# A change to a kernel

A Trainium2 kernel in raw Bass. Each change is traced through the code before it is run; then its result is given, and at the end why.

## The inputs

From the reference program:

~~~python
D_MODEL = 1024
BATCH = 1
SEQ = 1024
DEPTH = 1
PLE_DIM = 256
N_HEADS = 16
N_KV_HEADS = 2
HEAD_DIM = 64
GROUP = N_HEADS // N_KV_HEADS
ATTN_WIDTH = N_HEADS * HEAD_DIM
KV_WIDTH = N_KV_HEADS * HEAD_DIM
CONV_WIDTH = D_MODEL
CONV_KERNEL = 31
WINDOW = 128
BLOCK = 128
ROPE_DIM = HEAD_DIM // 4
ROPE_THETA = 500000.0
N_BRANCH = 2
EPS = 1e-6
MAX_POS_OFFSET = 1024
COL_SIZES = (CONV_WIDTH, CONV_WIDTH, CONV_WIDTH,
             ATTN_WIDTH, KV_WIDTH, KV_WIDTH, ATTN_WIDTH,
             D_MODEL, D_MODEL)
IN_WIDTH = sum(COL_SIZES)
kernel_name = "hybrid_conformer_conv_swa_sink_gated_merge"
_drawn_inputs = setup_inputs
def setup_inputs(seed: int = 0) -> dict:
    key = jax.random.key(seed)
    ks = jax.random.split(key, 20)
    f32 = jnp.float32
    x = jax.random.normal(ks[0], (BATCH, SEQ, D_MODEL), f32)
    p = jax.random.normal(ks[1], (DEPTH, BATCH, SEQ, PLE_DIM), f32)
    offsets = jax.random.randint(ks[2], (BATCH, 1), 0, MAX_POS_OFFSET, dtype=jnp.int32)
    positions = offsets + jnp.arange(SEQ, dtype=jnp.int32)[None, :]
    w_in = jax.random.normal(ks[3], (DEPTH, D_MODEL, IN_WIDTH), f32) * D_MODEL ** -0.5
    ln_pre = 1.0 + 0.05 * jax.random.normal(ks[4], (DEPTH, D_MODEL), f32)
    ln_post = 1.0 + 0.05 * jax.random.normal(ks[5], (DEPTH, D_MODEL), f32)
    w_dw = jax.random.normal(ks[6], (DEPTH, CONV_KERNEL, CONV_WIDTH), f32) * CONV_KERNEL ** -0.5
    b_dw = 0.02 * jax.random.normal(ks[7], (DEPTH, CONV_WIDTH), f32)
    conv_ln_g = 1.0 + 0.05 * jax.random.normal(ks[8], (DEPTH, CONV_WIDTH), f32)
    conv_ln_b = 0.02 * jax.random.normal(ks[9], (DEPTH, CONV_WIDTH), f32)
    w_pw = jax.random.normal(ks[10], (DEPTH, CONV_WIDTH, CONV_WIDTH), f32) * CONV_WIDTH ** -0.5
    sinks = 0.5 * jax.random.normal(ks[11], (DEPTH, N_HEADS), f32)
    w_br_conv = jax.random.normal(ks[12], (DEPTH, CONV_WIDTH, D_MODEL), f32) * CONV_WIDTH ** -0.5
    w_br_attn = jax.random.normal(ks[13], (DEPTH, ATTN_WIDTH, D_MODEL), f32) * ATTN_WIDTH ** -0.5
    w_out = jax.random.normal(ks[14], (DEPTH, D_MODEL, D_MODEL), f32) * D_MODEL ** -0.5
    w_ple_gate = jax.random.normal(ks[15], (DEPTH, D_MODEL, D_MODEL), f32) * D_MODEL ** -0.5
    w_ple_proj = jax.random.normal(ks[16], (DEPTH, PLE_DIM, D_MODEL), f32) * PLE_DIM ** -0.5
    return {"x": x, "p": p, "positions": positions, "w_in": w_in, "ln_pre": ln_pre,
            "ln_post": ln_post, "w_dw": w_dw, "b_dw": b_dw, "conv_ln_g": conv_ln_g,
            "conv_ln_b": conv_ln_b, "w_pw": w_pw, "sinks": sinks, "w_br_conv": w_br_conv,
            "w_br_attn": w_br_attn, "w_out": w_out, "w_ple_gate": w_ple_gate,
            "w_ple_proj": w_ple_proj}
def setup_inputs(seed=0):
    import zlib
    import numpy as np
    out = dict(_drawn_inputs(seed))
    spreads = {}
    factors = {'conv_ln_b': 4.323, 'sinks': 8.0}
    for name, (base, spread) in spreads.items():
        noise = np.random.default_rng([zlib.crc32(name.encode()), seed]).standard_normal(out[name].shape)
        drawn = base * np.exp(spread * noise) if base else spread * noise
        out[name] = __import__('jax').numpy.asarray(drawn.astype(out[name].dtype))
    for name, factor in factors.items():
        out[name] = (out[name] * factor).astype(out[name].dtype)
    return out
~~~

## The kernel

This version passes the check below. Parts that the changes do not touch are left out, as marked.

~~~python
from contextlib import ExitStack
import concourse.bass as bass
from concourse import mybir
F32 = mybir.dt.float32
F32R = mybir.dt.float32r
I32 = mybir.dt.int32
U32 = mybir.dt.uint32
ALU = mybir.AluOpType
ACT = mybir.ActivationFunctionType
AX_X = mybir.AxisListType.X
P = 128
D = 1024
S = 1024
KT = D // P
HALF = 512
PLE_KT = 2
TAPS = 31
PAD = TAPS - 1
HEADS = 16
NB = S // P
HD = 64
# ... lines 22 to 28 left out
Q0 = 34
C0 = 42
D0 = 50
E0 = 58
F0 = 66
G0 = 74
H0 = 82
I0 = 98
TILES = 114
WTILES = 98
PLE_STEPS = 2
COL = {name: 8 * j for j, name in enumerate(("ln_pre", "ln_post", "ln_g", "ln_b", "b_dw"))}
COL_TAPS = 40
COL_INV = COL_TAPS + KT * TAPS
COL_SGN = COL_INV + 1
NCOL = COL_SGN + 1
def build(nc, dram):
    with ExitStack() as ctx:
        def sem(name):
            return ctx.enter_context(nc.semaphore(name))
        KB = 1024
        start = (nc.sbuf_base + 31) // 32 * 32
        RA, RB, RC, RD, RE = (start + 32 * KB * j for j in range(5))
        W = start + 160 * KB
        G = W + 24 * KB
        def at(name, shape, dt, offset):
            return nc.alloc_sbuf_tensor_at(name, [P] + shape, dt, offset=offset)
        h_hi = at("h_hi", [KT, S], F32R, RA)
        h_lo = at("h_lo", [KT, S], F32R, RB)
        ple_out = at("ple_out", [KT, S], F32, RB)
        conv = at("conv", [KT, S], F32, RC)
        qo = at("qo", [KT, S], F32, RD)
# ... lines 61 to 68 stand in the diff
        sin_t = at("sin_t", [S], F32, RE + 16 * KB)
        rtmp = at("rtmp", [S], F32, RE + 20 * KB)
        v_t = at("v_t", [S], F32, RE + 24 * KB)
        k_raw = at("k_raw", [S], F32, RE + 28 * KB)
# ... lines 73 to 77 left out
        o_hi = at("o_hi", [KT, S], F32R, RE)
        o_lo = at("o_lo", [KT, S], F32R, RD)
        merged = at("merged", [KT, S], F32, RA)
        c_hi = at("c_hi", [KT, S], F32R, RB)
        c_lo = at("c_lo", [KT, S], F32R, RC)
# ... lines 83 to 88 left out
        x1_lo = at("x1_lo", [KT, S], F32R, RD)
        result = at("result", [KT, S], F32, RA)
        w_raw = at("w_raw", [2, KT * P], F32, W)
        w_hi = at("w_hi", [2, KT * P], F32R, W + 8 * KB)
# ... lines 93 to 98 stand in the diff
        work = at("work", [S], F32, G + 12 * KB)
        square = at("square", [HALF], F32, G + 14 * KB)
        q_blk = at("q_blk", [KT, P], F32, G + 12 * KB)
        sums = at("sums", [S], F32, G + 16 * KB)
        ident = at("ident", [P], F32, G + 20 * KB)
        ones = at("ones", [P], F32, G + 20 * KB + 512)
        upper = at("upper", [P], F32, G + 21 * KB)
        upper_q = at("upper_q", [P], F32, G + 21 * KB + 512)
        cols = at("cols", [NCOL], F32, G + 22 * KB)
# ... lines 108 to 113 left out
        half_g, half_b, mean_sq, rstd, expo = (names[n] for n in ("half_g", "half_b", "mean_sq", "rstd", "expo"))
        sinks, smax, nmax, esink, denom, rden = (names[n] for n in ("sinks", "smax", "nmax", "esink", "denom", "rden"))
        assert small <= nc.sbuf_usable_end
        psg = ctx.enter_context(nc.psum_tensor("psg", [P, 2, S], F32))
        psb = ctx.enter_context(nc.psum_tensor("psb", [P, 4, HALF], F32))
# ... lines 119 to 123 left out
        w_hi_ready = sem("w_hi_ready")
        w_lo_ready = sem("w_lo_ready")
        tile_done = sem("tile_done")
        ps_free = [sem("ps_free0"), sem("ps_free1")]
        spilled = [sem("spilled0"), sem("spilled1")]
        ple_spilled = [sem(f"ple_spilled{k}") for k in range(KT)]
        gate_loaded = [sem("gate_loaded0"), sem("gate_loaded1")]
        tanh_ready = sem("tanh_ready")
        gated = sem("gated")
        vec = sem("vec")
        pool_own = sem("pool_own")
        sq_made = sem("sq_made")
# ... lines 136 to 143 left out
        var_summed = sem("var_summed")
# ... lines 145 to 148 left out
        bcast_done = sem("bcast_done")
        full_ready = sem("full_ready")
        hi_ready = sem("hi_ready")
        lo_ready = sem("lo_ready")
        conv_done = sem("conv_done")
        csum_done = sem("csum_done")
# ... lines 155 to 158 left out
        mean_done = sem("mean_done")
        centred = sem("centred")
        qk_raw = sem("qk_raw")
        rope_done = sem("rope_done")
# ... lines 163 to 172 left out
        pt_ready = sem("pt_ready")
        pv_done = sem("pv_done")
        o_ready = sem("o_ready")
        ln_scaled = sem("ln_scaled")
        ln_tanh = sem("ln_tanh")
        ln_full = sem("ln_full")
# ... lines 179 to 183 left out
        banks01 = psb[:, 0:2, :].rearrange("p b s -> p (b s)")
        def score_banks(gp):
            return psb[:, 2 * (gp % 2):2 * (gp % 2) + 2, :].rearrange("p b (h k) -> p (b h) k", h=2)
        def col(name, k):
            return cols[:, k + COL[name]:k + COL[name] + 1]
        class Chain:
            def __init__(self, eng, s):
                self.eng, self.s, self.base, self.n = eng, s, 0, 0
            def step(self, ins):
                ins.then_inc(self.s, 1)
                self.n += 1
            def wait(self):
                self.eng.wait_ge(self.s, self.base + self.n)
            def enter(self, i, per, first=0):
                self.before, self.per = self.base + self.n, per
                self.base, self.n = (i - first) * per + self.before, 0
            def leave(self, times):
                assert self.n == self.per, (self.n, self.per)
# ... lines 202 to 207 stand in the diff
            def load_weights(step, slot, need=None):
                if need is not None:
                    sp.wait_ge(w_lo_ready, need)
                sp.dma_start(w_raw[:, slot, :], WALL[:, step, :]).then_inc(w_loaded[slot], 16)
# ... lines 212 to 214 left out
            for k in range(3):
                sp.dma_start(conv[:, k, :], XT[:, k, :]).then_inc(x_loaded[k], 16)
            load_weights(1, 1)
            for k in range(3, KT):
                sp.dma_start(conv[:, k, :], XT[:, k, :]).then_inc(x_loaded[k], 16)
# ... lines 220 to 239 left out
        def _(pe):
# ... lines 241 to 254 left out
            def first_pair():
                order = [(0, 0)] + [(slot, k - slot) for k in range(1, KT - 2) for slot in range(2)]
                order += [(0, KT - 2), (0, KT - 1)] + [(1, k) for k in range(KT - 3, KT)]
                for slot, k in order:
# ... lines 259 to 263 left out
                    for n, (w, r) in enumerate(((w_hi, h_hi), (w_lo, h_hi), (w_hi, h_lo))):
                        for h in range(2):
                            mm = nc.tensor.matmul(psg[:, slot, h * HALF:(h + 1) * HALF], w[:, slot, k * P:(k + 1) * P],
# ... lines 267 to 270 left out
            def tile(a2, j, rhs_hi, rhs_lo, ready=None, halves=(0, 1), beside=None):
                pe.wait_ge(w_lo_ready, a2 * 2 + (j + PLE_STEPS + 1))
                pe.wait_ge(ps_free[j], a2 + 4)
                product(j, rhs_hi, rhs_lo, ready, wslot=j, halves=halves, beside=beside)
            def pairs(first, last, rhs_hi, rhs_lo, ready=None, halves=(0, 1)):
                with pe.Fori(first // 2, last // 2) as i:
                    tile(i, 0, rhs_hi, rhs_lo, ready, halves)
                    tile(i, 1, rhs_hi, rhs_lo, None, halves)
            def norm_pair(first, rhs_hi, rhs_lo, ready, half, n):
# ... lines 280 to 287 left out
                tile(first // 2, 1, rhs_hi, rhs_lo, None, (half,), roots)
            def mean_square(ready, count, blocks=range(NB)):
                pe.wait_ge(ready, count)
                for c in blocks:
# ... lines 292 to 300 stand in the diff
            def p_tile_ready(k):
                pe.wait_ge(p_lo_ready, k + 1)
            pe.wait_ge(init_done, 1)
            for t in range(KT):
                if t % 4 == 0:
                    pe.wait_ge(w_lo_ready, t // 4 + 1)
                if t >= 2:
                    pe.wait_ge(ps_free[t % 2], t // 2)
                product(t % 2, p_hi, p_lo, kts=PLE_KT, wslot=t // 4, wk=(t % 4) * PLE_KT,
                        beside=p_tile_ready if t == 0 else None)
                if t == 4:
                    mean_square(sq_used, KT)
                if t == 5:
# ... lines 314 to 334 stand in the diff
                        pe.wait_ge(qk_ready, n * 2 + (3 if g or not first else 2))
                    for par in range(2):
                        if g == 1:
                            pe.wait_ge(prev_used, n * 4 + (par + 1))
                        elif not first and par == 0:
                            pe.wait_ge(pt_ready, n * 4)
                        elif not first:
                            pe.wait_ge(o_ready, n * 2)
                        for j in range(4):
# ... lines 344 to 346 left out
                            mm = nc.tensor.matmul(psb[:, 2 * par + j // 2, c + (P if first else 0):c + 2 * P],
# ... lines 348 to 350 left out
                def transposes(g):
# ... lines 352 to 356 left out
                    for gp in (2 * g, 2 * g + 1):
                        for j in range(4):
                            mm = nc.tensor.transpose(psb[:, gp % 2, j * P:(j + 1) * P], probs[:, 4 * gp + j, :], ident[:])
# ... lines 360 to 374 left out
            def attention(n, slot, c2, second=False):
                scores, _, _ = block_stages(n)
                _, last_transposes, last_outputs = block_stages(n - 1, second)
                def beside(k):
# ... lines 379 to 388 left out
            scores, _, _ = block_stages(0, True)
# ... lines 390 to 396 left out
            _, last_transposes, last_outputs = block_stages(NB - 1)
            def attention_end(k):
                if k == 2:
                    last_transposes(0)
                elif k == 4:
                    last_outputs(0)
# ... lines 403 to 414 stand in the diff
            pairs(H0, H0 + KT, m_hi, m_lo, 4 * KT, (0,))
            H1, I1 = H0 + KT, I0 + KT
            norm_pair(H1, m_hi, m_lo, None, 1, 3)
# ... lines 418 to 420 left out
            pairs(I1, TILES, x1_hi, x1_lo, 6 * KT, (1,))
        @block.gpsimd
        def _(pool):
# ... lines 424 to 487 stand in the diff
                act.nop(nofuse=True)
            def high(a2, j):
                act.wait_ge(w_loaded[j % 2], (a2 + j // 2) * 16 + 32)
                act.wait_ge(tile_done, a2 * 2 + (j + KT - 1))
                nc.scalar.activation(w_hi[:, j % 2, :], w_raw[:, j % 2, :], ACT.Copy).then_inc(w_hi_ready, 1)
            def product_done(a2, j):
                act.wait_ge(tile_done, a2 * 2 + (j + KT + 1))
            def read_out(a2, j):
                act.wait_ge(ps_free[j], a2 + 5)
            def split_high(dst, k, src, scale=1.0):
                settled()
                nc.scalar.activation(dst[:, k, :], src, ACT.Copy, scale=scale).then_inc(hi_ready, 1)
# ... lines 500 to 578 left out
            nc.scalar.activation(v_t[:], cos_t[:], ACT.Sin, scale=0.5).then_inc(sin_ready, 1)
            with act.Fori(1, KT) as i:
                glu_and_merge(i)
            product_done(K_TILE // 2, 0)
            nc.scalar.activation(k_raw[:], psg[:, 0, :], ACT.Copy).then_inc(qk_raw, 1)
            high(K_TILE // 2, 2)
# ... lines 585 to 595 stand in the diff
            query_pair(0)
            act.wait_ge(rope_done, 1)
            for g in range(2):
                for half in range(2):
                    act.dma_start(kdup[half * HD:(half + 1) * HD, g, :], k_raw[g * HD:(g + 1) * HD, :]).then_inc(k_dup, 16)
# ... lines 601 to 608 stand in the diff
            nc.scalar.activation(kblk[:, :, P:], kdup[:, :, 0:P], ACT.Copy).then_inc(qk_ready, 1)
            query_pair(KT // 2 - 1)
            act.wait_ge(rope_done, 1 + KT)
            nc.scalar.activation(q_blk[:, KT // 2:, :], qo[:, KT // 2:, 0:P], ACT.Copy).then_inc(qk_ready, 1)
            def load_qk(n):
                settled()
                nc.scalar.activation(q_blk[:], qo[:, :, bass.ds(n * P, P)], ACT.Copy).then_inc(qk_ready, 1)
                settled()
                nc.scalar.activation(kblk[:], kdup[:, :, bass.ds(n * P - P, 2 * P)], ACT.Copy).then_inc(qk_ready, 1)
# ... lines 618 to 625 left out
            def attention(n, first, last, c2, slot):
# ... lines 627 to 652 left out
                exps(3)
                product_done(c2, slot)
# ... lines 655 to 664 stand in the diff
                read_out(c2, slot)
                spill(GATES[:, n + KT, :], slot)
            c2 = C0 // 2
# ... lines 668 to 670 left out
            with act.Fori(1, NB // 2 - 1) as i:
                attention(i * 2, False, False, i + c2, 0)
                attention(i * 2 + 1, False, False, i + c2, 1)
            attention(NB - 2, False, False, c2 + NB // 2 - 1, 0)
# ... lines 675 to 725 stand in the diff
                act.dma_start(ring_h[:, 1, j, :], PLE[:, m, h * HALF:(h + 1) * HALF]).then_inc(ple_loaded[j], 16)
            for k in range(2):
# ... lines 728 to 743 left out
            def gate_tile(a2, j, m, h, more=True, again=True):
                half = slice(h * HALF, (h + 1) * HALF)
                product_done(a2, j)
                act.wait_ge(gated, m + (h * KT + 1))
                if again:
                    ple_back(*again)
                nc.scalar.activation(tanh_h[:], psg[:, j, half], ACT.Tanh, scale=0.5).then_inc(ps_free[j], 1)
                if more:
                    high(a2, j + 2)
# ... lines 753 to 771 left out
        def _(dve):
            own = Chain(dve, vec)
# ... lines 774 to 797 stand in the diff
                if k == 0:
                    nc.vector.tensor_copy(sums[:], sq[:]).then_inc(sq_used, 1)
# ... lines 800 to 811 stand in the diff
                if k < KT:
                    stt(conv[:, k, :], conv[:, k, :], col("ln_pre", k), banks01, ALU.mult, ALU.mult).then_inc(full_ready, 1)
# ... lines 814 to 819 stand in the diff
            own.step(nc.vector.tensor_scalar(cos_t[:], v_t[:], cols[:, COL_INV:COL_INV + 1], None, ALU.mult))
            own.wait()
            own.step(nc.vector.tensor_scalar(sin_t[:], cos_t[:], 0.15915494309189535, MAGIC, ALU.mult, ALU.add))
            own.wait()
            own.step(nc.vector.tensor_scalar(sin_t[:], sin_t[:], MAGIC, None, ALU.subtract))
            for part in TWO_PI:
                own.wait()
# ... lines 827 to 851 stand in the diff
                dve.wait_ge(trig_ready, 2)
                dve.nop(nofuse=True)
                nc.vector.stream_shuffle(rtmp[:], psg[:, slot, :], swap).then_inc(ps_free[slot], 1)
                dve.wait_ge(ps_free[slot], free)
                own.step(nc.vector.tensor_tensor(rtmp[:], rtmp[:], sin_t[:], ALU.mult))
# ... lines 857 to 873 stand in the diff
                def maxima(gp):
                    hs = slice(4 * gp, 4 * gp + 4)
                    dve.wait_ge(cur_copied, n * 4 + (gp + 1))
                    if first:
                        stt(probs[:, hs, :], heads(upper_q[:], 4), NEG, probs[:, hs, :], ALU.mult, ALU.add).then_inc(prev_used, 1)
# ... lines 879 to 902 left out
                def split_window(g):
                    for gp in (2 * g, 2 * g + 1):
# ... lines 905 to 911 left out
                        own.wait()
                        nc.vector.tensor_tensor(cur, ps, prev, ALU.subtract).then_inc(pt_ready, 1)
# ... lines 914 to 917 left out
                normalise(0)
                split_window(0)
# ... lines 920 to 930 stand in the diff
                own.enter(i, 2 * 16, 1)
# ... lines 932 to 975 stand in the diff
                    m = i * 2 + j
# ... lines 977 to 982 stand in the diff
            own.step(nc.vector.memset(sums[:], 0.0))
            own.wait()
            def add_square(a2, j, m, h):
                half = slice(h * HALF, (h + 1) * HALF)
                dve.wait_ge(ps_free[j], a2 + 5)
                dve.wait_ge(sq_used, m + (h + 1) * KT)
                nc.vector.tensor_tensor(sums[:, half], sums[:, half], square[:], ALU.add).then_inc(sq_used, 1)
            def x1_full(h, k):
                half = slice(h * HALF, (h + 1) * HALF)
                dve.wait_ge(bcast_done, 3 + h)
# ... lines 993 to 1006 left out
            def gate_tile(a2, j, m, h):
                half = slice(h * HALF, (h + 1) * HALF)
                dve.wait_ge(ps_free[j], a2 + 5)
                dve.wait_ge(ple_loaded[j], (a2 - (I0 // 2 - 1)) * 16)
                dve.wait_ge(out_ready, m + (h * KT + 1))
                stt(square[:], tanh_h[:], 1.0, ring_h[:, 1, j, :], ALU.add, ALU.mult).then_inc(gated, 1)
                dve.wait_ge(gated, m + (h * KT + 2))
# ... lines 1014 to 1025 stand in the diff
            dve.sem_inc(out_ready, 1)
            for m in range(KT):
                if m == 0:
# ... lines 1029 to 1038 stand in the diff
           w_pw, sinks, w_br_conv, w_br_attn, w_out, w_ple_gate, w_ple_proj):
    import numpy as np
    import concourse.bacc as bacc
# ... lines 1042 to 1047 left out
    first = np.stack([glu, val, gconv, gattn], axis=2).reshape(P, 4 * KT, KT * P)
# ... lines 1049 to 1052 left out
    taps = np.asarray(w_dw)[0].reshape(TAPS, KT, P).transpose(2, 1, 0).reshape(P, KT * TAPS)
# ... lines 1054 to 1056 left out
    cols = np.concatenate([per_tile(a) for a in (ln_pre, ln_post, conv_ln_g, conv_ln_b, b_dw)] +
# ... lines 1058 to 1078 left out
~~~

## The check

Each version is built for the chip and then run in the instruction-level simulator with its race detector on. The run must end, and the outputs must be finite and agree with the reference within bounds. A version can fail by a data race, a semaphore race, a deadlock, NaN or inf, wrong values, a read of memory that it has not written, or a refusal by the build. The simulator fills memory that was never written with NaN and refuses most reads of bytes that still belong to an earlier tile. The race detector takes semaphore waits and drains, with what follows from them, as order. Queue order serves between TensorE's matmuls and transposes, except in the row-tile case below; on another engine it does not order a compute instruction's write after an earlier compute instruction's read, whatever the distance. It also counts as data races, when nothing orders them, two engines on one PSUM bank and 32-partition quadrant, reads included; two matmuls from different row tiles of one tiling mode into one bank and quadrant; and two Pool instructions in which different Q7 cores both read or both write the same 16 partitions, the cores being counted from each operand's start partition. A wait on an engine's compute instruction covers its earlier compute instructions. Most reads of SBUF or PSUM bytes last written under another tensor's name are refused, padding included.

## Change 1, to the kernel above

~~~diff
--- before.py
+++ after.py
@@ -61,8 +61,8 @@
         p_raw = at("p_raw", [PLE_KT, S], F32, RD)
         p_hi = at("p_hi", [PLE_KT, S], F32R, RD + 8 * KB)
         p_lo = at("p_lo", [PLE_KT, S], F32R, RD + 16 * KB)
-        u_off = RD + 24 * KB
-        u = at("u", [PAD + S], F32, u_off)
+        u_size = (4 * (PAD + S) + 31) // 32 * 32
+        u = [at(f"u{j}", [PAD + S], F32, RD + 32 * KB - u_size * (2 - j)) for j in range(2)]
         kdup = at("kdup", [2, S], F32, RE)
         vkeys = at("vkeys", [NB, P], F32, RE + 8 * KB)
         cos_t = at("cos_t", [S], F32, RE + 12 * KB)
@@ -93,6 +93,7 @@
         w_lo = at("w_lo", [2, KT * P], F32R, W + 16 * KB)
         tanh_t = at("tanh_t", [S], F32, G)
         diag = at("diag", [NB, P], F32, G)
+        diag_ln = at("diag_ln", [NB, P], F32, G + 4 * KB)
         tanh_h = at("tanh_h", [HALF], F32, G + 2 * KB)
         ring_h = at("ring_h", [2, 2, HALF], F32, G + 4 * KB)
         ring = at("ring", [2, S], F32, G + 4 * KB)
@@ -202,6 +203,8 @@
                 self.base, self.n = self.before + self.per * times, 0
         def x1_beside(m):
             return range((m - 2) * 3 // 2, min(KT, (m - 1) * 3 // 2)) if m >= 2 else ()
+        def norm_beside(m):
+            return ((0,), (1, 2), (3,), (4, 5), (6,), (7,), (), ())[m]
         block = ctx.enter_context(nc.Block())
         @block.sync
         def _(sp):
@@ -292,9 +295,9 @@
                     mm = nc.tensor.matmul(psb[:, 2, c:c + 1], sums[:, c * P:(c + 1) * P], ones[:, 0:1],
                                           start=True, stop=True)
                 mm.then_inc(msq_done, 1)
-            def broadcast(n, banks=(0, 1)):
+            def broadcast(n, banks=(0, 1), source=diag):
                 pe.wait_ge(diag_ready, n)
-                dg = diag[:].rearrange("p c q -> p (c q)")
+                dg = source[:].rearrange("p c q -> p (c q)")
                 for h, bank in enumerate(banks):
                     mm = nc.tensor.matmul(psb[:, bank, :], ones[:], dg[:, h * HALF:(h + 1) * HALF], start=True, stop=True)
                 mm.then_inc(bcast_done, 1)
@@ -314,21 +317,16 @@
                     broadcast(1)
             first_pair()
             pairs(A0 + 2, Q0, h_hi, h_lo)
-            def conv_mean_and_values(k):
+            def turn_values(k):
                 if k != 1:
                     return
-                pe.wait_ge(csum_done, KT + 1)
-                for h in range(2):
-                    mm = nc.tensor.matmul(psb[:, h, :], ones[:], sums[:, h * HALF:(h + 1) * HALF], start=True, stop=True)
-                mm.then_inc(mean_done, 1)
                 pe.wait_ge(ps_free[1], 4 + V_TILE // 2 + 1)
                 for c in range(NB):
                     mm = nc.tensor.transpose(psb[:, 2 + c // 4, (c % 4) * P:(c % 4 + 1) * P], v_t[:, c * P:(c + 1) * P], ident[:])
                 mm.then_inc(v_turned, 1)
             tile(Q0 // 2, 0, h_hi, h_lo)
-            tile(Q0 // 2, 1, h_hi, h_lo, beside=conv_mean_and_values)
+            tile(Q0 // 2, 1, h_hi, h_lo, beside=turn_values)
             pairs(Q0 + 2, C0, h_hi, h_lo)
-            pe.wait_ge(centred, KT)
             def block_stages(n, first=False):
                 def scores(g):
                     if g == 0 or first:
@@ -403,12 +401,20 @@
                     last_transposes(1)
                 elif k == 6:
                     last_outputs(1)
-                elif k == 7:
-                    pe.wait_ge(o_ready, 2 * NB)
-                    mean_square(var_summed, KT + 1)
+            def conv_mean(k):
+                if k != 1:
+                    return
+                pe.wait_ge(csum_done, KT + 1)
+                pe.wait_ge(pt_ready, 4 * NB)
+                pe.wait_ge(o_ready, 2 * NB)
+                for h in range(2):
+                    mm = nc.tensor.matmul(psb[:, h, :], ones[:], sums[:, h * HALF:(h + 1) * HALF], start=True, stop=True)
+                mm.then_inc(mean_done, 1)
             tile(D0 // 2, 0, h_hi, h_lo, beside=attention_end)
-            tile(D0 // 2, 1, h_hi, h_lo, beside=lambda k: broadcast(2) if k == 4 else None)
-            pairs(D0 + 2, E0, h_hi, h_lo)
+            tile(D0 // 2, 1, h_hi, h_lo, beside=conv_mean)
+            pairs(D0 + 2, D0 + 6, h_hi, h_lo)
+            tile(D0 // 2 + 3, 0, h_hi, h_lo, beside=lambda k: mean_square(var_summed, KT + 1) if k == 1 else None)
+            tile(D0 // 2 + 3, 1, h_hi, h_lo, beside=lambda k: broadcast(2, source=diag_ln) if k == 1 else None)
             pairs(E0, F0, o_hi, o_lo, KT)
             pairs(F0, G0, c_hi, c_lo, 2 * KT)
             pairs(G0, H0, y_hi, y_lo, 3 * KT)
@@ -424,64 +430,22 @@
             own = Chain(pool, pool_own)
             nc.gpsimd.memset(ones[:], 1.0).then_inc(init_done, 1)
             own.step(nc.gpsimd.memset(expo[:], -0.5))
-            def low_part(step, slot):
-                pool.wait_ge(w_hi_ready, step + 1)
-                nc.gpsimd.tensor_tensor(w_lo[:, slot, :], w_raw[:, slot, :], w_hi[:, slot, :].bitcast(F32),
-                                        ALU.subtract).then_inc(w_lo_ready, 1)
-            def low(a2, j):
-                low_part(a2 * 2 + (PLE_STEPS + j), j % 2)
             def rsqrt(n, c=slice(0, NB)):
                 pool.wait_ge(msq_ready, n)
                 own.wait()
                 nc.gpsimd.tensor_tensor(rstd[:, c], mean_sq[:, c], expo[:, c], ALU.pow).then_inc(rstd_ready, 1)
-            def add_conv(i):
-                pool.wait_ge(conv_done, i + 2)
-                pool.wait_ge(csum_done, i + 1)
-                nc.gpsimd.tensor_tensor(sums[:], sums[:], conv[:, i, :], ALU.add).then_inc(csum_done, 1)
-            pool.wait_ge(w_lo_ready, 1)
-            low_part(1, 1)
             rsqrt(1)
             nc.gpsimd.memset(sums[:], 0.0).then_inc(csum_done, 1)
-            for j in range(6):
-                low(0, j)
             pool.wait_ge(sin_ready, 1)
             own.step(nc.gpsimd.tensor_tensor(cos_t[:], v_t[:], v_t[:], ALU.mult))
             own.wait()
             nc.gpsimd.tensor_scalar(cos_t[:], cos_t[:], -2.0, 1.0, ALU.mult, ALU.add).then_inc(trig_ready, 1)
             nc.gpsimd.tensor_scalar(sin_t[:], sin_t[:], cols[:, COL_SGN:COL_SGN + 1], None, ALU.mult).then_inc(trig_ready, 1)
-            with pool.Fori(1, KT) as i:
-                low(i * 2, 2)
-                add_conv(i - 1)
-                low(i * 2, 3)
-                low(i * 2, 4)
-                low(i * 2, 5)
-            low(Q0 // 2, 0)
-            add_conv(KT - 1)
-            low(Q0 // 2, 1)
             pool.wait_ge(mean_done, 1)
             nc.gpsimd.memset(sums[:], 0.0).then_inc(var_summed, 1)
-            pool.wait_ge(spilled[1], 16 * 8)
-            with pool.Fori(0, KT // 2) as i:
-                low(i + Q0 // 2 + 1, 0)
-                low(i + Q0 // 2 + 1, 1)
-                for j in range(2):
-                    c = i * 2 + j
-                    pool.wait_ge(centred, c + 1)
-                    pool.wait_ge(var_summed, c + 1)
-                    nc.gpsimd.tensor_tensor(ring[:, 1, :], conv[:, c, :], conv[:, c, :], ALU.mult).then_inc(sq_made, 1)
-                    pool.wait_ge(sq_made, c + 1)
-                    nc.gpsimd.tensor_tensor(sums[:], sums[:], ring[:, 1, :], ALU.add).then_inc(var_summed, 1)
-            def lows(first, last):
-                with pool.Fori(first // 2, last // 2) as i:
-                    low(i, 0)
-                    low(i, 1)
-            lows(Q0 + 10, D0 + 2)
             rsqrt(2)
-            lows(D0 + 2, H0 + KT + 2)
             rsqrt(3, slice(0, NB // 2))
-            lows(H0 + KT + 2, I0 + 2)
             rsqrt(4, slice(NB // 2, NB))
-            lows(I0 + 2, TILES)
         @block.scalar
         def _(act):
             def settled():
@@ -585,11 +549,11 @@
             product_done(K_TILE // 2, 1)
             act.wait_ge(trig_ready, 1)
             nc.scalar.activation(v_t[:], psg[:, 1, :], ACT.Copy).then_inc(ps_free[1], 1)
-            def query_pair(i):
+            def query_pair(i, conv_over=False):
                 for j in range(2):
                     high(i + Q0 // 2, j + 1)
                     product_done(i + Q0 // 2, j)
-                    if j == 0:
+                    if conv_over:
                         act.wait_ge(conv_done, KT + 1)
                     settled()
                     nc.scalar.activation(qo[:, i * 2 + j, :], psg[:, j, :], ACT.Copy).then_inc(qk_raw, 1)
@@ -601,8 +565,8 @@
             act.wait_ge(v_turned, 1)
             nc.scalar.activation(vkeys[:].rearrange("p c d -> p (c d)"), psb[:, 2:4, :].rearrange("p b s -> p (b s)"),
                                  ACT.Copy).then_inc(v_ready, 1)
-            with act.Fori(1, KT // 2 - 1) as i:
-                query_pair(i)
+            query_pair(1)
+            query_pair(2, True)
             act.wait_ge(rope_done, 1 + KT // 2)
             act.wait_ge(k_dup, 64)
             nc.scalar.activation(q_blk[:, 0:KT // 2, :], qo[:, 0:KT // 2, 0:P], ACT.Copy).then_inc(qk_ready, 1)
@@ -655,10 +619,10 @@
                 if not first:
                     act.wait_ge(ps_free[1 - slot], c2 + 4 + slot)
                 nc.scalar.activation(tanh_t[:], psg[:, slot, :], ACT.Tanh, scale=0.5).then_inc(tanh_ready, 1)
+                high(c2, slot + 2)
                 if not last:
                     load_qk(n + 1)
                 outputs(0)
-                high(c2, slot + 2)
                 outputs(1)
                 if not last:
                     load_v(n + 1)
@@ -675,51 +639,63 @@
             attention(NB - 1, False, True, c2 + NB // 2 - 1, 1)
             act.wait_ge(spilled[0], 16 * 12)
             act.wait_ge(spilled[1], 16 * 12)
-            with act.Fori(0, KT // 2) as i:
-                a2 = i + D0 // 2
-                for j in range(2):
-                    m = i * 2 + j
-                    product_done(a2, j)
-                    act.wait_ge(full_ready, m + KT)
-                    act.wait_ge(bcast_done, 2)
-                    nc.scalar.activation(tanh_t[:], psg[:, j, :], ACT.Tanh, scale=0.5).then_inc(tanh_ready, 1)
-                    high(a2, j + 2)
-                    act.wait_ge(full_ready, m + (KT + 1))
-                    split_high(o_hi, m, qo[:, m, :], 0.5)
-                    act.wait_ge(ln_scaled, m + 1)
-                    act.wait_ge(ln_full, m + 1 if j == 0 else m)
-                    settled()
-                    nc.scalar.activation(ring[:, j, :], conv[:, m, :], ACT.Tanh, bias=half_b[:, bass.ds(m, 1)],
-                                         scale=half_g[:, bass.ds(m, 1)]).then_inc(ln_tanh, 1)
-            act.wait_ge(ln_full, KT + 1)
+            def square_conv(c):
+                act.wait_ge(centred, c + 1)
+                if c >= 2:
+                    act.wait_ge(var_summed, c)
+                nc.scalar.activation(ring[:, c % 2, :], conv[:, c, :], ACT.Square).then_inc(sq_made, 1)
+            for m in range(KT):
+                a2, j = (D0 + m) // 2, m % 2
+                product_done(a2, j)
+                act.wait_ge(full_ready, m + KT)
+                nc.scalar.activation(tanh_t[:], psg[:, j, :], ACT.Tanh, scale=0.5).then_inc(tanh_ready, 1)
+                high(a2, j + 2)
+                act.wait_ge(full_ready, m + (KT + 1))
+                split_high(o_hi, m, qo[:, m, :], 0.5)
+                if m < KT // 2:
+                    square_conv(2 * m)
+                    square_conv(2 * m + 1)
             def load_gate(r, slot, a2):
                 act.wait_ge(ps_free[slot], a2 + 4)
                 act.dma_start(ring[:, slot, :], GATES[:, r, :]).then_inc(gate_loaded[slot], 16)
-            with act.Fori(0, KT // 2) as i:
-                a2 = i + E0 // 2
-                for j in range(2):
-                    m = i * 2 + j
-                    load_gate(m, j, a2)
-                    if j == 0:
-                        act.wait_ge(tile_done, E0 + KT)
-                    split_high(c_hi, m, conv[:, m, :], 0.5)
-                    high(a2, j + 2)
+            def norm_tanh(k):
+                act.wait_ge(ln_scaled, k + 1)
+                if k >= 2:
+                    act.wait_ge(ln_full, k - 1)
+                nc.scalar.activation((tanh_t, work)[k % 2][:], conv[:, k, :], ACT.Tanh, bias=half_b[:, k:k + 1],
+                                     scale=half_g[:, k:k + 1]).then_inc(ln_tanh, 1)
+            def c_high(k):
+                act.wait_ge(ln_full, k + 1)
+                split_high(c_hi, k, conv[:, k, :], 0.5)
+            act.wait_ge(bcast_done, 2)
+            for m in range(KT):
+                a2, j = (E0 + m) // 2, m % 2
+                load_gate(m, j, a2)
+                if m == 0:
+                    act.wait_ge(tile_done, E0 + KT)
+                for k in norm_beside(m):
+                    norm_tanh(k)
+                    if k > 0:
+                        c_high(k - 1)
+                high(a2, j + 2)
+                if m == KT - 1:
+                    c_high(KT - 1)
             with act.Fori(0, KT // 2) as i:
                 a2 = i + F0 // 2
                 for j in range(2):
                     m = i * 2 + j
                     load_gate(m + KT, j, a2)
+                    high(a2, j + 2)
                     read_out(a2, j)
                     split_high(y_hi, m, work[:], 0.5)
-                    high(a2, j + 2)
             with act.Fori(0, KT // 2) as i:
                 a2 = i + G0 // 2
                 for j in range(2):
                     m = i * 2 + j
                     load_gate(m + 2 * KT, j, a2)
+                    high(a2, j + 2)
                     act.wait_ge(full_ready, m + (2 * KT + 1))
                     split_high(m_hi, m, merged[:, m, :], 0.5)
-                    high(a2, j + 2)
             def x_back(h, k):
                 act.dma_start(ring_h[:, 0, k % 2, :], XT[:, k, h * HALF:(h + 1) * HALF]).then_inc(x_again[k % 2], 16)
             def ple_back(h, m, j):
@@ -774,24 +750,28 @@
             stt = nc.vector.scalar_tensor_tensor
             def product_done(a2, j):
                 dve.wait_ge(tile_done, a2 * 2 + (j + KT + 1))
+            def low(step, slot):
+                dve.wait_ge(w_hi_ready, step + 1)
+                nc.vector.tensor_tensor(w_lo[:, slot, :], w_raw[:, slot, :], w_hi[:, slot, :].bitcast(F32),
+                                        ALU.subtract).then_inc(w_lo_ready, 1)
+            def tile_low(t):
+                low(t + PLE_STEPS, t % 2)
             def split_low(dst, hi, k, src, count, scale=1.0):
                 dve.wait_ge(hi_ready, count)
                 stt(dst[:, k, :], src, scale, hi[:, k, :].bitcast(F32), ALU.mult, ALU.subtract).then_inc(lo_ready, 1)
             def variance(n, c=slice(0, NB)):
                 dve.wait_ge(msq_done, n)
                 nc.vector.tensor_scalar(mean_sq[:, c], psb[:, 2, c], 1.0 / D, EPS, ALU.mult, ALU.add).then_inc(msq_ready, 1)
-            def diagonal(n, c=slice(0, NB)):
+            def diagonal(n, c=slice(0, NB), into=diag):
                 k = c.stop - c.start
                 dve.wait_ge(rstd_ready, n)
-                nc.vector.tensor_tensor(diag[:, 0:k, :], ident[:].rearrange("p (a q) -> p a q", a=1).to_broadcast([P, k, P]),
+                nc.vector.tensor_tensor(into[:, 0:k, :], ident[:].rearrange("p (a q) -> p a q", a=1).to_broadcast([P, k, P]),
                                         rstd[:, c].rearrange("p (c a) -> p c a", a=1).to_broadcast([P, k, P]),
                                         ALU.mult).then_inc(diag_ready, 1)
-            dve.wait_ge(w_hi_ready, 1)
-            nc.vector.tensor_tensor(w_lo[:, 0, :], w_raw[:, 0, :], w_hi[:, 0, :].bitcast(F32), ALU.subtract).then_inc(w_lo_ready, 1)
+            low(0, 0)
             for k in range(PLE_KT):
                 dve.wait_ge(p_hi_ready, k + 1)
                 nc.vector.tensor_tensor(p_lo[:, k, :], p_raw[:, k, :], p_hi[:, k, :].bitcast(F32), ALU.subtract).then_inc(p_lo_ready, 1)
-            nc.vector.memset(u[:, 0:PAD], 0.0).then_inc(conv_done, 1)
             for k in range(KT):
                 dve.wait_ge(sq_ready, k + 1)
                 sq = (tanh_t, work)[k % 2]
@@ -800,12 +780,15 @@
                 else:
                     dve.wait_ge(sq_used, k)
                     nc.vector.tensor_tensor(sums[:], sums[:], sq[:], ALU.add).then_inc(sq_used, 1)
+                if k == 3:
+                    low(1, 1)
             dve.wait_ge(consts_loaded, 16 * 5)
             taps = cols[:, COL_TAPS:COL_TAPS + KT * TAPS]
             own.step(nc.vector.tensor_scalar(taps, taps, 0.5, None, ALU.mult))
             own.step(nc.vector.tensor_scalar(half_g[:], cols[:, COL["ln_g"]:COL["ln_g"] + KT], 0.5, None, ALU.mult))
             own.step(nc.vector.tensor_scalar(half_b[:], cols[:, COL["ln_b"]:COL["ln_b"] + KT], 0.5, None, ALU.mult))
             variance(1)
+            tile_low(0)
             diagonal(1)
             dve.wait_ge(bcast_done, 1)
             for k in range(KT + 1):
@@ -814,6 +797,8 @@
                 if k > 0:
                     dve.wait_ge(ple_spilled[k - 1], 16)
                     split_low(h_lo, h_hi, k - 1, conv[:, k - 1, :], k)
+                if k == 2:
+                    tile_low(1)
             dve.wait_ge(pos_loaded, 16)
             own.step(nc.vector.tensor_copy(v_t[:], k_raw[:].bitcast(I32)))
             own.wait()
@@ -827,25 +812,52 @@
                 own.step(stt(cos_t[:], sin_t[:], -part, cos_t[:], ALU.mult, ALU.add))
             own.wait()
             nc.vector.tensor_scalar(cos_t[:], cos_t[:], 3.1415925, -3.1415925, ALU.min, ALU.max).then_inc(ang_ready, 1)
-            with dve.Fori(0, KT) as i:
-                own.enter(i, TAPS)
+            tile_low(2)
+            dve.wait_ge(tile_done, KT)
+            nc.vector.memset(u[0][:, 0:PAD], 0.0)
+            nc.vector.memset(u[1][:, 0:PAD], 0.0).then_inc(conv_done, 1)
+            def conv_input(i):
                 product_done(i * 2, 1)
                 dve.wait_ge(ps_free[0], i * 2 + 5)
-                dve.wait_ge(conv_done, i + 1)
-                stt(u[:, PAD:], tanh_t[:], 1.0, psg[:, 1, :], ALU.add, ALU.mult).then_inc(ps_free[1], 1)
-                dve.wait_ge(ps_free[1], i * 2 + 5)
-                def tap(j):
-                    return cols[:, bass.ds(i * TAPS + (COL_TAPS + j), 1)]
-                acc = conv[:, i, :]
-                own.step(nc.vector.tensor_scalar(acc, u[:, 0:S], tap(0), cols[:, bass.ds(i + COL["b_dw"], 1)], ALU.mult, ALU.add))
-                own.step(nc.vector.tensor_scalar(work[:], u[:, 1:1 + S], tap(1), None, ALU.mult))
-                for j in range(2, TAPS):
-                    dst = (acc, work[:])[j % 2]
-                    dve.wait_ge(vec, own.base + own.n - 1)
-                    own.step(stt(dst, u[:, j:j + S], tap(j), dst, ALU.mult, ALU.add))
-                own.wait()
-                nc.vector.tensor_tensor(acc, acc, work[:], ALU.add).then_inc(conv_done, 1)
-            own.leave(KT)
+                if i >= 2:
+                    dve.wait_ge(conv_done, i)
+                stt(u[i % 2][:, PAD:], tanh_t[:], 1.0, psg[:, 1, :], ALU.add, ALU.mult).then_inc(ps_free[1], 1)
+            def add_to_mean(i):
+                dve.wait_ge(conv_done, i + 2)
+                dve.wait_ge(csum_done, i + 1)
+                nc.vector.tensor_tensor(sums[:], sums[:], conv[:, i, :], ALU.add).then_inc(csum_done, 1)
+            def conv_steps():
+                for i in range(KT):
+                    def tap(j):
+                        return cols[:, COL_TAPS + i * TAPS + j:COL_TAPS + i * TAPS + j + 1]
+                    acc, src = conv[:, i, :], u[i % 2]
+                    dve.wait_ge(ps_free[1], i * 2 + 5)
+                    own.step(nc.vector.tensor_scalar(acc, src[:, 0:S], tap(0), col("b_dw", i), ALU.mult, ALU.add))
+                    yield
+                    if i > 0:
+                        add_to_mean(i - 1)
+                        yield
+                    dve.wait_ge(conv_done, i + 1)
+                    own.step(nc.vector.tensor_scalar(work[:], src[:, 1:1 + S], tap(1), None, ALU.mult))
+                    yield
+                    for j in range(2, TAPS):
+                        dst = (acc, work[:])[j % 2]
+                        dve.wait_ge(vec, own.base + own.n - 1)
+                        own.step(stt(dst, src[:, j:j + S], tap(j), dst, ALU.mult, ALU.add))
+                        yield
+                    own.wait()
+                    nc.vector.tensor_tensor(acc, acc, work[:], ALU.add).then_inc(conv_done, 1)
+                    yield
+                add_to_mean(KT - 1)
+            steps = conv_steps()
+            def taps(n):
+                for _ in range(n):
+                    next(steps, None)
+            for t in range(2, Q0 - 1):
+                if t % 4 == 2:
+                    conv_input(t // 4)
+                tile_low(t + 1)
+                taps(7 if t % 2 == 0 else 8)
             swap = [p ^ 8 if p < 16 else p for p in range(32)]
             def rope(t, slot, count, free):
                 dve.wait_ge(qk_raw, count)
@@ -857,17 +869,14 @@
                 own.step(nc.vector.tensor_tensor(t, t, cos_t[:], ALU.mult))
                 own.wait()
                 nc.vector.tensor_tensor(t, t, rtmp[:], ALU.add).then_inc(rope_done, 1)
+            tile_low(Q0)
+            taps(4)
             rope(k_raw[:], 0, 1, K_TILE // 2 + 5)
-            with dve.Fori(0, KT // 2) as i:
-                own.enter(i, 4)
-                dve.wait_ge(mean_done, 1)
-                for j in range(2):
-                    c = i * 2 + j
-                    stt(conv[:, c, :], banks01, -1.0 / D, conv[:, c, :], ALU.mult, ALU.add).then_inc(centred, 1)
-                for j in range(2):
-                    dve.wait_ge(rope_done, i * 2 + (j + 1))
-                    rope(qo[:, i * 2 + j, :], j, i * 2 + (j + 2), i + (Q0 // 2 + 5))
-            own.leave(KT // 2)
+            for j in range(KT):
+                tile_low(Q0 + 1 + j)
+                taps(5 if j < 4 else 40)
+                dve.wait_ge(rope_done, j + 1)
+                rope(qo[:, j, :], j % 2, j + 2, (Q0 + j) // 2 + 5)
             def heads(ap, n):
                 return ap.rearrange("p (a q) -> p a q", a=1).to_broadcast([P, n, P])
             def attention(n, first, c2, slot):
@@ -920,11 +929,11 @@
                 normalise(1)
                 dve.wait_ge(tanh_ready, n + 1)
                 dve.wait_ge(spilled[slot], (c2 - C0 // 2) * 16 + 16 * 8)
-                if slot == 1:
-                    dve.wait_ge(var_summed, KT + 1)
                 stt(ring[:, slot, :], tanh_t[:], 1.0, psg[:, slot, :], ALU.add, ALU.mult).then_inc(ps_free[slot], 1)
+                low(c2 * 2 + (slot + 2 + PLE_STEPS), slot)
                 split_window(1)
             c2 = C0 // 2
+            tile_low(C0 + 1)
             attention(0, True, c2, 0)
             attention(1, False, c2, 1)
             with dve.Fori(1, NB // 2) as i:
@@ -932,44 +941,67 @@
                 attention(i * 2, False, i + c2, 0)
                 attention(i * 2 + 1, False, i + c2, 1)
             own.leave(NB // 2 - 1)
+            def centre(c):
+                dve.wait_ge(mean_done, 1)
+                stt(conv[:, c, :], banks01, -1.0 / D, conv[:, c, :], ALU.mult, ALU.add).then_inc(centred, 1)
+            def add_to_variance(c):
+                dve.wait_ge(sq_made, c + 1)
+                dve.wait_ge(var_summed, c + 1)
+                nc.vector.tensor_tensor(sums[:], sums[:], ring[:, c % 2, :], ALU.add).then_inc(var_summed, 1)
             own.wait()
-            dve.sem_inc(ln_full, 1)
-            variance(2)
-            dve.wait_ge(ps_free[1], D0 // 2 + 4)
-            diagonal(2)
-            dve.wait_ge(bcast_done, 2)
-            with dve.Fori(0, KT // 2) as i:
-                own.enter(i, 2)
-                a2 = i + D0 // 2
-                for j in range(2):
-                    m = i * 2 + j
-                    dve.wait_ge(tanh_ready, m + (KT + 1))
-                    stt(work[:], tanh_t[:], 1.0, psg[:, j, :], ALU.add, ALU.mult).then_inc(ps_free[j], 1)
-                    dve.wait_ge(ps_free[j], i + (D0 // 2 + 5))
-                    nc.vector.tensor_tensor(qo[:, m, :], qo[:, m, :], work[:], ALU.mult).then_inc(full_ready, 1)
-                    nc.vector.tensor_tensor(conv[:, m, :], conv[:, m, :], banks01, ALU.mult).then_inc(ln_scaled, 1)
-                    split_low(o_lo, o_hi, m, qo[:, m, :], m + (KT + 1), 0.5)
-                    dve.wait_ge(ln_tanh, m + 1)
-                    own.step(nc.vector.tensor_scalar(conv[:, m, :], conv[:, m, :], cols[:, bass.ds(m + COL["ln_g"], 1)],
-                                                     cols[:, bass.ds(m + COL["ln_b"], 1)], ALU.mult, ALU.add))
-                    own.wait()
-                    stt(conv[:, m, :], ring[:, j, :], 1.0, conv[:, m, :], ALU.add, ALU.mult).then_inc(ln_full, 1)
-            own.leave(KT // 2)
+            for m in range(KT):
+                a2, j = (D0 + m) // 2, m % 2
+                if m == 6:
+                    variance(2)
+                dve.wait_ge(tanh_ready, m + (KT + 1))
+                stt(work[:], tanh_t[:], 1.0, psg[:, j, :], ALU.add, ALU.mult).then_inc(ps_free[j], 1)
+                tile_low(D0 + m + 2)
+                dve.wait_ge(ps_free[j], a2 + 5)
+                nc.vector.tensor_tensor(qo[:, m, :], qo[:, m, :], work[:], ALU.mult).then_inc(full_ready, 1)
+                if m < KT // 2:
+                    centre(2 * m)
+                    centre(2 * m + 1)
+                split_low(o_lo, o_hi, m, qo[:, m, :], m + (KT + 1), 0.5)
+                if m < KT // 2:
+                    add_to_variance(2 * m)
+                    add_to_variance(2 * m + 1)
+                if m == 6:
+                    diagonal(2, into=diag_ln)
+            def norm_scale(k):
+                dve.wait_ge(bcast_done, 2)
+                nc.vector.tensor_tensor(conv[:, k, :], conv[:, k, :], banks01, ALU.mult).then_inc(ln_scaled, 1)
+            def norm_finish(k):
+                dve.wait_ge(ln_tanh, k + 1)
+                own.step(nc.vector.tensor_scalar(conv[:, k, :], conv[:, k, :], col("ln_g", k), col("ln_b", k), ALU.mult, ALU.add))
+                own.wait()
+                stt(conv[:, k, :], (tanh_t, work)[k % 2][:], 1.0, conv[:, k, :], ALU.add, ALU.mult).then_inc(ln_full, 1)
+            def c_low(k):
+                split_low(c_lo, c_hi, k, conv[:, k, :], k + (2 * KT + 1), 0.5)
             def gate(a2, j, r):
                 product_done(a2, j)
                 dve.wait_ge(gate_loaded[j], r * 16)
-            with dve.Fori(0, KT // 2) as i:
-                for j in range(2):
-                    m = i * 2 + j
-                    split_low(c_lo, c_hi, m, conv[:, m, :], m + (2 * KT + 1), 0.5)
-                    gate(i + E0 // 2, j, i + 1)
-                    stt(merged[:, m, :], ring[:, j, :], 1.0, psg[:, j, :], ALU.add, ALU.mult).then_inc(ps_free[j], 1)
+            for m in range(KT):
+                a2, j = (E0 + m) // 2, m % 2
+                for k in norm_beside(m):
+                    norm_scale(k)
+                    if k > 0:
+                        norm_finish(k - 1)
+                    if k > 1:
+                        c_low(k - 2)
+                if m == 6:
+                    norm_finish(KT - 1)
+                    c_low(KT - 2)
+                gate(a2, j, m // 2 + 1)
+                stt(merged[:, m, :], ring[:, j, :], 1.0, psg[:, j, :], ALU.add, ALU.mult).then_inc(ps_free[j], 1)
+                tile_low(E0 + m + 2)
+            c_low(KT - 1)
             with dve.Fori(0, KT // 2) as i:
                 for j in range(2):
                     m = i * 2 + j
                     gate(i + F0 // 2, j, i + 5)
                     dve.wait_ge(lo_ready, m + 3 * KT)
                     nc.vector.tensor_tensor(work[:], psg[:, j, :], ring[:, j, :], ALU.mult).then_inc(ps_free[j], 1)
+                    low(i * 2 + (j + F0 + 2 + PLE_STEPS), j)
                     split_low(y_lo, y_hi, m, work[:], m + (3 * KT + 1), 0.5)
             with dve.Fori(0, KT // 2) as i:
                 for j in range(2):
@@ -977,6 +1009,7 @@
                     gate(i + G0 // 2, j, i + 9)
                     dve.wait_ge(full_ready, m + 2 * KT)
                     stt(work[:], ring[:, j, :], 1.0, psg[:, j, :], ALU.add, ALU.mult).then_inc(ps_free[j], 1)
+                    low(i * 2 + (j + G0 + 2 + PLE_STEPS), j)
                     dve.wait_ge(ps_free[j], i + (G0 // 2 + 5))
                     nc.vector.tensor_tensor(merged[:, m, :], merged[:, m, :], work[:], ALU.add).then_inc(full_ready, 1)
                     split_low(m_lo, m_hi, m, merged[:, m, :], m + (4 * KT + 1), 0.5)
@@ -1014,12 +1047,14 @@
                 stt(result[:, m, half], square[:], 0.5, wout[:, m, half], ALU.mult, ALU.add).then_inc(out_ready, 1)
             with dve.Fori(0, KT // 2) as i:
                 for j in range(2):
+                    low(i * 2 + (j + H0 + 2 + PLE_STEPS), j)
                     add_square(i + H0 // 2, j, i * 2 + j, 0)
             for m in range(KT):
                 if m == 0:
                     variance(3, slice(0, NB // 2))
                     diagonal(3, slice(0, NB // 2))
                 some_x1(0, m)
+                tile_low(H0 + KT + m + 2)
                 add_square((H0 + KT + m) // 2, m % 2, m, 1)
             dve.wait_ge(sq_used, 3 * KT)
             dve.sem_inc(gated, 1)
@@ -1029,10 +1064,12 @@
                     variance(4, slice(NB // 2, NB))
                     diagonal(4, slice(NB // 2, NB))
                 some_x1(1, m)
+                tile_low(I0 + m + 2)
                 gate_tile((I0 + m) // 2, m % 2, m, 0)
-            with dve.Fori(0, KT // 2) as i:
-                for j in range(2):
-                    gate_tile(i + (I0 + KT) // 2, j, i * 2 + j, 1)
+            for m in range(KT):
+                if m < KT - 2:
+                    tile_low(I0 + KT + m + 2)
+                gate_tile((I0 + KT + m) // 2, m % 2, m, 1)
 SHAPES = {"xT": [P, KT, S], "pT": [P, PLE_KT, S], "weights": [P, PLE_STEPS + WTILES, KT * P], "cols": [P, NCOL],
           "masks": [P, 3, P], "positions": [P, S], "sinks_b": [P, HEADS]}
 def kernel(x, p, positions, w_in, ln_pre, ln_post, w_dw, b_dw, conv_ln_g, conv_ln_b,
~~~

### Trace

1. Hunks in order.
- `u` becomes two buffers at the top of RD, each `u_size` bytes.
- `diag_ln` added at G+4K, 4 KiB, over `ring`/`ring_h`.
- `norm_beside` added.
- PE: `broadcast` takes a source; the conv mean moves from Q0 to D0 tile 1; the `centred` wait goes; `mean_square` and `broadcast(2)` move to D0 tiles 6 and 7.
- Pool: all `low` and `add_conv` work and the variance loop of squares and sums removed.
- ACT: `query_pair` waits; attention `high` moved up; D0, E0, F0, G0 loops rewritten.
- DVE: takes all `w_lo` subtractions, the conv as a generator, centring, variance sums and the layernorm.

2. `u` space. `u_size` = 4·1054 = 4216, rounded up to 4224. u[0] starts at RD+32768−8448 = RD+24320 and u[1] at RD+28544. `p_lo` ends at RD+24 KiB = 24576, so u[0] overlaps its last 256 bytes. The pad memset of u[0] covers RD+24320..24440, inside `p_lo`[1, 960:990]. PE reads `p_lo` in the PLE tiles; the memset follows `dve.wait_ge(tile_done, KT)`, and eight PLE tiles end at `tile_done`=8. This closes.

3. `qo` spans RD, 4 KiB per tile. u[0] at 24320 lies in qo[5] (20480..24576) and qo[6]; u[1] lies in qo[6] (24576..28672) and qo[7]. Does ACT write qo[5] before the conv stops reading u? `query_pair(2, True)` writes qo[4] and qo[5] after `conv_done >= KT+1`. `conv_done` is 1 from the memset plus 8 sums = 9, reached after every tap. `query_pair(KT//2-1)` writes 6 and 7 later in the same queue. qo[0..3] end at 16384, clear of both. The reads are DVE instructions before the last `conv_done`; covered.

4. Can DVE deadlock there? `taps(5 if j < 4 else 40)`: the conv must finish before rope j=4 waits on qk_raw 6. Steps per channel: 1 + (1 if i>0) + 1 + 29 + 1 = 32 for i=0 and 33 otherwise; total 32+7·33 = 263, plus the last `add_to_mean` after the final yield. Main loop t=2..32 is 31 trips: 16 even (7) and 15 odd (8) = 112+120 = 232. `taps(4)` = 236; j=0..3 gives 20 = 256; j=4 gives 40, past 263, and runs `add_to_mean(7)`. Finished before rope(qo[4]). In that trip `tile_low(Q0+5)` = tile 39 needs w_hi_ready for step 41.

5. Does that high precede the stuck point? `query_pair(2)` does `high(2+17, 1)`, then waits. In the pattern, `high(a2, j)` serves tile 2a2+j, so `high(19,1)` is tile 39, issued before `conv_done` is awaited. For j=0 product_done(19,0) needs tile 38, whose low is `tile_low(38)` at j=3. ACT then waits conv_done; DVE at j=4 does tile_low(39), taps, completes. No cycle.

6. Conv input timing. `conv_input(i)` at t=4i+2, i=0..7 (t=2..30). Taps consumed before conv_input(1) at t=6: t=2..5 gives 30 steps of 32, none needing u[1]. Before conv_input(2) at t=10: 60; channel 0 done at 32, so `conv_done` 2 is met. Before conv_input(i): 30i steps. For i=7: 210; `conv_done >= 7` needs six channels, 32+5·33 = 197 steps. Met. For i=6: 180 against five channels 164. Does a channel start before its input? Channel i starts at 32+33(i−1) > 30i. Fine. The write to u[i%2] follows reads of channel i−2, covered by `conv_done >= i`, whose producer follows them on DVE.

7. `def taps(n)` shadows the earlier `taps = cols[...]`; the slice is used before redefinition, and no printed later read uses it as an AP. Inside `tap(j)`, `i` is a generator local. Harmless.

8. `own` chain interleaving: in a channel, step j waits `own.n - 1`. Stepping between taps happens only through `own.step` in rope (4 steps, printed `own.wait()` there). When rope's steps intervene, `n-1` covers more than before, including both preceding taps. The final `own.wait()` covers both accumulators. In the normal case tap j waits until tap j−2 is done. tap(2) at acc: steps were acc then work, wait n−1 covers acc. Good. `work` is used by the squares earlier, read through `sq_used`. Reads of work by `sums` add precede; `work` write in channel 0 follows `conv_done >= 1`, an increment after those reads on DVE. For i>0 `conv_done >= i+1` covers the last read of work.

9. `add_to_mean(i-1)`: `conv_done >= i+1`, `csum_done >= i`; Pool's memset of sums gives 1, then DVE gives 2..9. PE waits KT+1 = 9. The Pool memset follows `rsqrt(1)`, which waits msq_ready and thus the PE reads of sums.

10. D0: `conv_mean` in tile 1 at k==1 waits csum_done 9, `pt_ready` 4·8, `o_ready` 16. It writes psb banks 0,1 and raises mean_done. `pt_ready` is raised by `split_window` readings of banks; attention_end runs in tile 0 earlier, so last_outputs precedes. Pool then zeros sums, var_summed=1. Are other psb 0,1 reads, such as ACT's, covered? `o_ready` comes after the outputs; their producers stand in unprinted lines.

11. DVE D0, m=0: waits tanh_ready 9, writes work, frees bank, tile_low(52), needing ACT `high(25,2)`: after tile_done 25·2+0+7 = 57. Then centre(0), centre(1) wait mean_done, which sits in tile 51 at k=1. Tile 51 needs `ps_free[1]` and w_lo for 51. attention(7) slot 1 lowers tile C0+7+2 = 51. Good. ACT at m=0: split_high, then square_conv(0) waits centred 1. DVE split_low waits hi_ready 9, given before squares. add_to_variance waits sq_made. No cycle. m=1: ACT product_done tile 51, fine.

12. Ring: square_conv writes ring[:, c%2]; c=0,1 has no wait on the attention spill DMAs except `spilled` 16·12 for both slots, printed before. c≥2 waits var_summed ≥ c, i.e. add c−2 done (var_summed = c−2+2). Good. PE mean_square waits 9 in tile D0+6; `psb[:,2]` then. variance(2) at DVE m=6 waits msq_done, in tile 56 at k==1; tile 56's lows were issued at m=4. At m=6 variance(2) precedes tanh wait, fine. rsqrt(2) by Pool; diagonal(2) into diag_ln = ring[:,0] region (G+4K..8K). Last read of ring[:,0] was add_to_variance(6) on DVE, var_summed 8, covered by msq_done. Tile 57 broadcast at k==1 reads it; DVE issues diagonal after m=6 split_low, which needs ACT split_high only. ACT m=6 needs tile 56. `tile_low(D0+8)` at m=6 needs high(28,2) after tile_done 63, tile 56 finished: no dependence on 57. Good.

13. E0, ACT: bcast_done 2, then load_gate(0,0) writes ring slot 0 by DMA after ps_free[0] ≥ 33; the broadcast read diag_ln there, closed by bcast_done. Names: ring written under ring before read. norm_tanh(0) writes tanh_t: tanh_t was last read by DVE at m=7's stt, ordered by ps_free[1]; ACT's own full_ready wait m+KT+1 follows it. work read for qo multiply likewise full_ready 16.

14. norm_beside: 0;1,2;3;4,5;6;7. DVE: scale(k), finish(k−1), c_low(k−2). ACT: tanh(k), c_high(k−1). tanh(k) waits ln_full k−1: finish(k−2), performed before scale(k). c_high(k−1) waits ln_full k, finish(k−1) done after scale(k); fine. m=6: finish(7), c_low(6); c_high(7) at ACT m=7 and c_low(7) last. DVE c_low(6) needs c_high(6), made at ACT m=5. c_lo[k] overlays conv[k] (RC): in-place, same element subtract. c_hi is RB = h_lo, guarded by tile_done E0+8 = 66, i.e. all D0 tiles. DVE gate at m=0 needs tile 58 which needs o_lo.

15. E0 weight supply: ACT m=0 waits tile_done 66 then norm_tanh(0) then high(29,2), tile 60. DVE m=0: norm_scale, gate(tile 58), tile_low(60). ACT m=1: load_gate(1,1) waits ps_free[1] ≥ 33, D0's. norm 1,2 need ln_scaled 2,3; DVE reaches after tile_low(60), supplied. m=2 ACT load_gate(2,0) waits ps_free 34, DVE m=0 read. No cycle; banks01 reads end at k=7.

16. F0/G0 move `high` earlier. F0 ACT high(33,2) waits tile_done 73, DVE low after the tensor_tensor into work. DVE low needs high, issued before read_out. Fine. F0 DVE's work write waits lo_ready m+24, ordering split_low's read of work; ACT's split_high read was awaited by hi_ready. At m=0, DVE's normalise reads of work ended in ln_full earlier. H0: DVE low(i*2+j+84) step; last `tile_low(I0+KT+m+2)`, m<6, reaches 113. The H0 loops give 84..91, 92..99, 100..107, 108..113: complete. The ACT loops that run the highs there are left out but unchanged in count.

17. Attention: `high(c2, slot+2)` waits tile 2c2+slot done; DVE low of tile 2c2+slot+2 follows its stt. `tile_low(C0+1)` covers 43, with Q0 loop up to 42. ACT `outputs(1)` needs split_window(1), after low; high precedes. Step index c2·2+slot+4 = tile+2. The chain in the Fori: no steps added.

18. Engine legality: ACT Square SBUF to SBUF, DVE subtract, at most one PSUM operand in each stt. DVE's F32R output with bitcast inputs stands in the passing form. w_raw reuse: load waits w_lo_ready, raised now by DVE in the same step order 0,1,2,...; step 1 at k==3, step 2 tile_low(0), step 3 at k==2. PE PLE t=4 waits w_lo_ready 2, with mean_square at t==4 needing sq_used KT, whose adds surround low(1): ACT's high for step 1 may be in unprinted lines; it fed Pool before and so precedes nothing on DVE visibly.

19. Forecast: no fault follows from the printed lines. The riskiest access is qo[5] over u[0]'s first bytes; `query_pair(2, True)` with `conv_done` at 9 closes it. Residual risk lies in unprinted ACT ordering around step 1 and the banks 0,1 handover at `conv_mean`.

Verdict before the run: it passes the check (chance of passing: 75 in 100).

### Result

The version passed the check. It also gave the right result on a Trainium2 chip.

## Why change 1 passed

A near version read memory that it had not written, or went out of bounds:

~~~text
RuntimeError: Attempt to read data for sbuf tensor p_lo_56 (id: 13) accessed memory that's potentially conflicting with
  - u0_57 (line 55, 
~~~

From that version to this one:

~~~diff
--- before.py
+++ after.py
@@ -686,7 +686,7 @@
                     m = i * 2 + j
                     load_gate(m + KT, j, a2)
+                    high(a2, j + 2)
                     read_out(a2, j)
                     split_high(y_hi, m, work[:], 0.5)
-                    high(a2, j + 2)
             with act.Fori(0, KT // 2) as i:
                 a2 = i + G0 // 2
@@ -694,7 +694,7 @@
                     m = i * 2 + j
                     load_gate(m + 2 * KT, j, a2)
+                    high(a2, j + 2)
                     act.wait_ge(full_ready, m + (2 * KT + 1))
                     split_high(m_hi, m, merged[:, m, :], 0.5)
-                    high(a2, j + 2)
             def x_back(h, k):
                 act.dma_start(ring_h[:, 0, k % 2, :], XT[:, k, h * HALF:(h + 1) * HALF]).then_inc(x_again[k % 2], 16)
@@ -773,6 +773,4 @@
                 dve.wait_ge(p_hi_ready, k + 1)
                 nc.vector.tensor_tensor(p_lo[:, k, :], p_raw[:, k, :], p_hi[:, k, :].bitcast(F32), ALU.subtract).then_inc(p_lo_ready, 1)
-            nc.vector.memset(u[0][:, 0:PAD], 0.0)
-            nc.vector.memset(u[1][:, 0:PAD], 0.0).then_inc(conv_done, 1)
             for k in range(KT):
                 dve.wait_ge(sq_ready, k + 1)
@@ -816,4 +814,7 @@
             nc.vector.tensor_scalar(cos_t[:], cos_t[:], 3.1415925, -3.1415925, ALU.min, ALU.max).then_inc(ang_ready, 1)
             tile_low(2)
+            dve.wait_ge(tile_done, KT)
+            nc.vector.memset(u[0][:, 0:PAD], 0.0)
+            nc.vector.memset(u[1][:, 0:PAD], 0.0).then_inc(conv_done, 1)
             def conv_input(i):
                 product_done(i * 2, 1)
@@ -874,5 +875,5 @@
             for j in range(KT):
                 tile_low(Q0 + 1 + j)
-                taps(5 if j < 5 else 40)
+                taps(5 if j < 4 else 40)
                 dve.wait_ge(rope_done, j + 1)
                 rope(qo[:, j, :], j % 2, j + 2, (Q0 + j) // 2 + 5)
~~~

The easiest place to break is the start of the new `u[0]`. Its offset is 32768 − 2·4224 = 24320 bytes into RD, while `p_lo` runs to 24576, so they share 256 bytes. The pad memset covers 120 of them, `p_lo[:, 1, 960:990]`. PE still needs those values for the PLE products.

`dve.wait_ge(tile_done, KT)` stands before both memsets. Eight PLE tiles bring `tile_done` to 8, as the offset in `product_done` (KT + 1 for tile 0) also implies. The check's rule that a wait on an engine's compute instruction covers its earlier compute instructions then orders every `p_lo` read first.

The near version ran the memsets directly after DVE wrote `p_lo`. PE's later read met bytes last written as `u0`. The message names `p_lo_56` and `u0_57`, and the check's rule on another tensor's name refuses the read.

Two of its other differences look like hangs, not run. With `taps(5 if j < 5 else 40)` the conv stands at 236 + 25 = 261 of 263 steps when `rope(qo[4])` waits for `qk_raw` 6, while ACT waits for `conv_done` 9. In G0, `high` after the `full_ready` wait would cycle with DVE's `low` before that increment. Here `j < 4` reaches 263 at j=4, and `high` comes first.

The trace in hindsight. Step 2 decided it: the 256-byte overlap and the `tile_done` wait. Steps 3 to 5 closed the conv against the queries.

False:
- Step 8, "rope (4 steps": each rope makes 2; the removed `own.enter(i, 4)` covered two ropes.
- Step 11, "25·2+0+7 = 57": `high(25, 2)` waits for 59.
- Step 12, "tile_done 63": `high(28, 2)` waits for 65.
- Step 16, "waits tile_done 73": `high(33, 2)` waits for 75.
- Step 16, "low(i*2+j+84) step": the step passed is i*2+j+86; 84 onward are the tile numbers.

None changes a conclusion. Step 16 names G0 but traces F0 alone; G0 is where moving `high` matters. Step 19 ranks `qo[5]` riskiest, whereas the near run broke on `p_lo`. Steps 10 and 18 rested on left-out lines; the pass settles them for the simulator, and the correct chip run supports the values.

To carry over. When a buffer is enlarged over the tail of an older tensor, compute the overlap in bytes and check that the first write, even a small pad memset, waits for the older tensor's last reader on the other engine.
